# A change to a kernel

A Trainium2 kernel in raw Bass. Each change is traced through the code before it is run; then its result is given, and at the end why.

## The inputs

From the reference program:

~~~python
D_MODEL = 1024
BATCH = 1
SEQ = 256
DEPTH = 1
CHUNK = 64
EPS = 1e-6
N_BRANCH = 2
CONV_DIM = D_MODEL
CONV_WIDTH = 3
SSM_EXPAND = 2
D_SSM = SSM_EXPAND * D_MODEL
SSM_HEAD_DIM = 64
SSM_HEADS = D_SSM // SSM_HEAD_DIM
SSM_GROUPS = 8
SSM_STATE = 128
SSM_CONV_WIDTH = 4
SSM_CONV_DIM = D_SSM + 2 * SSM_GROUPS * SSM_STATE
DT_MIN = 1e-3
DT_MAX = 1e-1
D_FF = 4 * D_MODEL
N_MOD = 6
HEAD_DIM = 64
FOX_HEADS = 8
DIFF_HEADS = 4
FOX_WIDTH = FOX_HEADS * HEAD_DIM
DIFF_WIDTH = DIFF_HEADS * 2 * HEAD_DIM
MIX_WIDTH = FOX_WIDTH + DIFF_WIDTH
IN_WIDTH = 3 * FOX_WIDTH + FOX_HEADS + 3 * DIFF_WIDTH
D_FF_2 = ((8 * D_MODEL // 3 + 255) // 256) * 256
BLOCK_Q = 128
_drawn_inputs = setup_inputs
def setup_inputs(seed=0):
    out = dict(first_inputs(seed))
    for name, value in second_inputs(seed + 1).items():
        if name != "x":
            out[name + "_2"] = value
    return out
def setup_inputs(seed=0):
    import zlib
    import numpy as np
    out = dict(_drawn_inputs(seed))
    spreads = {}
    factors = {'ssm_conv_b': 8.0,
     'd_skip': 7.037,
     'ssm_norm_w': 3.275,
     'ln1_g_2': 8.0,
     'ln2_g_2': 8.0,
     'b_f_2': 8.0,
     'fox_qk_g_2': 8.0,
     'diff_qk_g_2': 8.0,
     'diff_lam_2': 3.197,
     'diff_norm_g_2': 26.428}
    for name, (base, spread) in spreads.items():
        noise = np.random.default_rng([zlib.crc32(name.encode()), seed]).standard_normal(out[name].shape)
        drawn = base * np.exp(spread * noise) if base else spread * noise
        out[name] = __import__('jax').numpy.asarray(drawn.astype(out[name].dtype))
    for name, factor in factors.items():
        out[name] = (out[name] * factor).astype(out[name].dtype)
    return out
~~~

## The kernel

This version passes the check below. Parts that the changes do not touch are left out, as marked.

~~~python
from contextlib import ExitStack
import numpy as np
import concourse.bass as bass
from concourse import mybir
F32 = mybir.dt.float32
F32R = mybir.dt.float32r
I32 = mybir.dt.int32
ALU = mybir.AluOpType
ACT = mybir.ActivationFunctionType
AX_X = mybir.AxisListType.X
P = 128
T = 256
TT = T // P
# ... lines 14 to 19 left out
HEADS = 32
# ... lines 21 to 25 left out
NEG = -1.0e30
# ... lines 27 to 35 left out
    def __init__(self, kind, j, part, kts, cols, act, kt0=0, k=0, nk=1):
        self.kind, self.j, self.part, self.kts, self.cols = kind, j, part, kts, cols
# ... lines 38 to 47 left out
    def add(kind, j, w, r0, rows, c0, cols, act, kt0=0, k=0, nk=1):
# ... lines 49 to 78 left out
    for kind, j, c0 in (("dq", 0, 1544), ("dk", 0, 2056), ("fg", 0, 1536), ("dq", 1, 1800), ("dk", 1, 2312),
                        ("fq", 0, 0), ("fk", 0, 512), ("fq", 1, 256), ("fk", 1, 768),
                        ("dv", 0, 2568), ("dv", 1, 2824), ("fv", 0, 1024), ("fv", 1, 1280)):
# ... lines 82 to 99 left out
        if s.kind in ("xbc", "up", "dq", "o2", "gt") and s.j == 0:
# ... lines 101 to 155 left out
def build(nc, a, out):
# ... lines 157 to 159 left out
    for n, s in enumerate(steps):
        first.setdefault((s.kind, s.j, s.k), n)
    start_of = {}
    for n, s in enumerate(steps):
        start_of.setdefault(s.kind, n)
    QK_ORDER = [(s.kind, s.j) for s in steps if s.kind in ("dq", "dk", "fq", "fk")]
    X0, C0, Z0, I0 = (start_of[k] for k in ("xbc", "cc", "z", "dq"))
    SCAN0 = C0 + 1
    SOFT_AT = X0 + 5
    CUM_AT = SOFT_AT + 3
# ... lines 170 to 180 left out
    for m, n in enumerate(col_step):
        col_at.setdefault(n, []).append(m)
# ... lines 183 to 189 left out
    for k, kind in enumerate(("up", "gt")):
# ... lines 191 to 197 left out
    SETTLE_AT = {start_of["gs"] + 2: "M4", U0 + 6: "M1", G0 + 5: "M1"}
# ... lines 199 to 201 left out
    FG = start_of["fg"]
    FAR_AT = W0 + 2
    D_LAST = max(n for n in range(NS) if steps[n].kind == "dn")
# ... lines 205 to 214 stand in the diff
            stream.append(("col", m))
    with ExitStack() as ctx, ExitStack() as programs:
        def sb(name, shape, dt=F32, stack=ctx):
            return stack.enter_context(nc.sbuf_tensor(name, shape, dt))
# ... lines 219 to 224 left out
        S = Sems()
# ... lines 226 to 231 left out
        arena = ExitStack()
# ... lines 233 to 237 left out
        mc = sb("mc", [P, KB, T], F32, arena)
        arena.close()
        arena = ExitStack()
# ... lines 241 to 244 left out
        arena = ExitStack()
# ... lines 246 to 248 left out
        arena = ExitStack()
# ... lines 250 to 257 left out
        arena = ExitStack()
# ... lines 259 to 261 left out
        arena = ExitStack()
# ... lines 263 to 265 left out
        arena = ExitStack()
# ... lines 267 to 269 left out
        arena = ExitStack()
# ... lines 271 to 276 left out
        sb("arena", [P, 8 * KB * T + KB * NX])
# ... lines 278 to 287 left out
        tri = sb("tri", [P, T])
        mask_st = sb("mask_st", [P, P])
        mask_r = sb("mask_r", [P, P], F32R)
        ident_r = sb("ident_r", [P, P], F32R)
        pick = sb("pick", [P, HEADS], F32R)
# ... lines 293 to 299 left out
        cv = sb("cv", [P, 2, T])
        cct = sb("cct", [P, 2, T])
        gt = sb("gt", [P, 2, T])
        sq = sb("sq", [P, 4, T])
# ... lines 304 to 310 stand in the diff
        arena.close()
        maps = sb("maps", [P, 3 * 2 * 3 * P])
        seg, ex, sc = (maps[:, i * 6 * P:(i + 1) * 6 * P].rearrange("p (a b) -> p a b", b=3 * P) for i in range(3))
        colw = sb("colw", [P, 2, D])
# ... lines 315 to 320 left out
        EXS = [ex[:, 0, :], ex[:, 1, :], exb[:, :], qr[:, 0:3 * P]]
# ... lines 322 to 325 left out
        dta = sb("dta", [P, TT, 2 * HEADS])
        nac = sb("nac", [P, TT, HEADS])
# ... lines 328 to 334 left out
        M0, M1, M2, M3, M4 = (ctx.enter_context(nc.psum_tensor(f"m{i}", [P, 512], F32)) for i in range(5))
        Z_BANK = [(M1, "M1"), (M2, "M2"), (M3, "M3"), (M0, "M0")]
        BANK = {f"acc{i}": b for i, b in enumerate(acc)} | {"M0": M0, "M1": M1, "M2": M2, "M3": M3, "M4": M4}
        PV_BANK = ["M4"] * 4 + ["M4", "M1", "M2", "M0"]
# ... lines 339 to 348 left out
        def dest(i):
            for base, hi, lo, n0 in ((HID2, hidh, hidl, 0), (U4, uh, ul, 0), (MX, mxh, mxl, None), (U3, uh, ul, 0),
                                     (HID, hidh, hidl, 0), (U2, uh, ul, 0), (MG, ych, ycl, 0), (YS, ysh, ysl, 0),
                                     (YC, ych, ycl, 0), (U1, uh, ul, 0)):
                if i >= base:
                    b = i - base
                    if n0 is None:
                        b = (b + 4) % 8
                    return hi[:, b, :], lo[:, b, :]
        def operands(base):
            return {U1: (uh, ul), YC: (ych, ycl), YS: (ysh, ysl), MG: (ych, ycl), U2: (uh, ul), HID: (hidh, hidl),
                    U3: (uh, ul), MX: (mxh, mxl), U4: (uh, ul), HID2: (hidh, hidl)}[base]
        def raw_of(n):
            if n == 0:
                return first_w[:, :, :]
            return raw[:, (n - 1) % NRAW, 0:steps[n].kts, 0:steps[n].cols]
        def raw_name(n):
            return f"raw_in{(n - 1) % NRAW}" if n else "first_in"
# ... lines 367 to 373 stand in the diff
                return "qk_raw", NB * QK_ORDER.index((s.kind, s.j)) + nb + 1
            return {
                "fg": ("fg_z", 1), "xbc": ("conv_done", i + 1), "cc": ("cc_out", i + 1),
# ... lines 377 to 411 left out
        def first_late(n):
            return LATE.get(n, 1) % 2 == 0
# ... lines 414 to 416 left out
        for s_ in steps:
            unfinished.append(unfinished[-1] + (not s_.last))
# ... lines 419 to 425 left out
        def _(sp):
            sp.dma_start(cact[:, :], a["c_rows"][0:1, :].to_broadcast([P, D])).then_inc(S("c_in"), 16)
            sp.dma_start(par_all[:, :], a["params"]).then_inc(S("par_in"), 16)
            sp.dma_start(xT[:, :, :], a["x"].rearrange("p (k t) -> p k t", t=T)).then_inc(S("x_in"), 16)
            for item in stream:
                kind, n = item
# ... lines 432 to 437 stand in the diff
                        sp.wait_ge(S("col_sum"), n - 1)
                    sp.dma_start(colw[:, n % 2, :], a["ada_cols"][n]).then_inc(S(f"col_in{n % 2}"), 16)
                    continue
                if kind == "ada":
                    sp.dma_start(ada_w[:, n, :, :], a["ada_tiles"][n].rearrange("p (b k) -> p b k", k=D))\
                      .then_inc(S(f"ada_in{n}"), 16)
                    continue
                if kind == "dt":
                    sp.wait_ge(S("ada_sum"), NB * 7)
                    sp.dma_start(dt_raw[:, :, :], a["dt_w"].rearrange("p (k c) -> p k c", c=HEADS)).then_inc(S("dt_in"), 16)
                    continue
                if n - NRAW >= NAT:
                    sp.wait_ge(S("lo_ready"), n - NRAW - NAT + 1)
                    if n - NRAW in TAILS:
                        sp.wait_ge(S("lo_tail"), TAILS.index(n - NRAW) + 1)
                elif n - NRAW >= 1:
                    sp.wait_ge(S("acc_ready"), steps[n - NRAW].g + NB)
                s = steps[n]
                src = a["tiles"][s.tile] if s.full else a[f"rest{s.tile}"]
                sp.dma_start(raw_of(n), src.rearrange("p (k c) -> p k c", c=s.cols)).then_inc(S(raw_name(n)), 16)
            for b in range(KB):
                sp.wait_ge(S("x_ready"), 4 * KB + b + 1)
                sp.dma_start(out[:, b * T:(b + 1) * T], xT[:, b, :]).then_inc(S("out_done"), 16)
            sp.wait_ge(S("out_done"), 16 * KB)
        @block.gpsimd
        def _(pool):
            pool.memset(ident[:, :], 0.0).then_inc(S("pc"), 1)
            pool.memset(ones[:, :], 1.0).then_inc(S("pc"), 1)
            pool.memset(blk64[:, :], 0.0).then_inc(S("pc"), 1)
            pool.memset(tri[:, :], 1.0).then_inc(S("pc"), 1)
            pool.memset(mask_st[:, :], 0.0).then_inc(S("pc"), 1)
            pool.memset(mask_ts[:, :], 0.0).then_inc(S("pc"), 1)
            pool.memset(eps[:, 0:1], EPS).then_inc(S("pc"), 1)
            pool.memset(stg[:, :, 0:3], 0.0).then_inc(S("pc"), 1)
            distf = ex[:, 0, :]
            disti = ex[:, 1, :].bitcast(I32)
            pool.iota(disti[:, 0:P], pattern=[[1, P]], base=0, channel_multiplier=-1).then_inc(S("pc"), 1)
            pool.iota(disti[:, P:3 * P], pattern=[[1, T]], base=-P, channel_multiplier=-1).then_inc(S("pc"), 1)
            pool.wait_ge(S("pc"), 10)
            pool.affine_select(out=ident[:, :], in_=ident[:, :], compare_op=ALU.not_equal, fill=1.0, base=0,
                               pattern=[[-1, P]], channel_multiplier=1).then_inc(S("pc"), 1)
            for i, o in enumerate((0, HD)):
                pool.wait_ge(S("pc"), 11 + i)
                pool.memset(blk64[o:o + HD, o:o + HD], 1.0).then_inc(S("pc"), 1)
            pool.wait_ge(S("pc"), 13)
            pool.affine_select(out=tri[:, :], in_=tri[:, :], compare_op=ALU.is_ge, fill=0.0, base=0,
                               pattern=[[1, T]], channel_multiplier=-1).then_inc(S("pc"), 1)
            pool.affine_select(out=mask_st[:, :], in_=mask_st[:, :], compare_op=ALU.is_ge, fill=NEG, base=0,
                               pattern=[[1, P]], channel_multiplier=-1).then_inc(S("pc"), 1)
            pool.tensor_copy(distf, disti).then_inc(S("pc"), 1)
            pool.wait_ge(S("pc"), 16)
            for dst, src in ((mask_ts, mask_ts[:, :]), (dist_ts, distf)):
                pool.affine_select(out=dst[:, 0:P], in_=src[:, 0:P], compare_op=ALU.is_ge, fill=NEG, base=0,
                                   pattern=[[-1, P]], channel_multiplier=1).then_inc(S("pc"), 1)
                pool.affine_select(out=dst[:, P:3 * P], in_=src[:, P:3 * P], compare_op=ALU.is_ge, fill=NEG, base=P,
                                   pattern=[[-1, T]], channel_multiplier=1).then_inc(S("pc"), 1)
            pool.memset(eps[:, 1:2], EPS * EPS).then_inc(S("pc"), 1)
            pool.tensor_copy(mask_r[:, :], mask_st[:, :]).then_inc(S("pc"), 1)
            pool.tensor_copy(ident_r[:, :], ident[:, :]).then_inc(S("pc"), 1)
            pool.memset(eps_ones[:, :], EPS).then_inc(S("pc"), 1)
            pool.memset(mx[:, T:NX], 1.0).then_inc(S("pc"), 1)
# ... lines 499 to 508 stand in the diff
                for x in range(2 if n == 2 else 1):
                    k = square_at(n, b, x)
                    pool.wait_ge(S("xsq"), k + 1)
# ... lines 512 to 519 left out
            def lo_part(i):
                hi, lo = dest(i)
                pool.wait_ge(S("act_hi"), i + 1)
                pool.tensor_tensor(lo, uf[:, i, :] if i < YC else fr[:, i % NF, :], hi.bitcast(F32), ALU.subtract).then_inc(S("act_lo"), 1)
            def attn_slot(at):
                for c in PV_AT.get(at - 2, ()):
                    if c < 4:
                        lo_part(MX + c)
                for c in PV_AT.get(at, ()):
                    if c >= 4 and c % 2:
                        lo_part(MX + 4 + (c - 4) // 2)
            def gx_lo(norm, b):
# ... lines 532 to 534 left out
                if b == 0:
                    pool.wait_ge(S("sh_hi"), k + 1)
                    pool.tensor_tensor(gxl[:, :, T:NX], SH[norm].unsqueeze(2).to_broadcast([P, KB, 2]),
                                       gxh[:, :, T:NX].bitcast(F32), ALU.subtract)
                pool.tensor_tensor(gxl[:, b, 0:T], cct[:, b % 2, :], gxh[:, b, 0:T].bitcast(F32), ALU.subtract)\
                    .then_inc(S("gx_lo"), 1)
            pool.wait_ge(S("xroot"), 1)
            pool.wait_ge(S("ada_sum"), NB)
            for b in range(KB):
                pool.tensor_tensor(uf[:, b, :], xT[:, b, :], rt[:, 0, :], ALU.mult).then_inc(S("f_ready"), 1)
                if b:
                    lo_part(U1 + b - 1)
            lo_part(U1 + KB - 1)
            def split_tail(n):
                pool.wait_ge(S("lo_ready"), n - NAT + 1)
                hi, lo = (w[:, n % NHL, TAIL_KT:KB, :] for w in (w_hi, w_lo))
                pool.tensor_tensor(lo, raw_of(n)[:, TAIL_KT:KB, :], hi.bitcast(F32), ALU.subtract).then_inc(S("lo_tail"), 1)
            for n in range(NS):
                s = steps[n]
                if n + 2 in TAILS:
                    split_tail(n + 2)
                for nb in range(NB):
                    if split_late(n):
                        attn_slot(NB * (n - I0) + nb)
                    if s.kind == "cb":
                        lo_part(YC + NB * s.j + nb)
# ... lines 561 to 566 stand in the diff
                if 1 <= zs < 9:
                    k = 2 * (zs % 2)
                    pool.wait_ge(S("zsq"), NB * zs)
                    pool.tensor_tensor(sq[:, k, :], sq[:, k, :], sq[:, k + 1, :], ALU.add).then_inc(S("zpair"), 1)
# ... lines 571 to 597 left out
                if n == FG + 2:
                    pool.wait_ge(S("nlf_done"), 1)
                    pool.tensor_copy(fcum_t[2 * HEADS:P, :], ident[2 * HEADS:P, 0:1].to_broadcast([P - 2 * HEADS, 3 * P]))\
# ... lines 601 to 611 left out
        def _(act):
# ... lines 613 to 619 left out
            def hi_part(i, shift=None):
# ... lines 621 to 623 left out
                if shift is None:
                    act.activation(hi, x, ACT.Copy).then_inc(S("act_hi"), 1)
                else:
                    act.activation(hi, x, ACT.Identity, bias=shift)
                    act.activation(x, x, ACT.Identity, bias=shift).then_inc(S("act_hi"), 1)
# ... lines 629 to 645 left out
            def inverse_root(dst, sums, n, done):
                link(act.activation(dst, sums, ACT.Ln, bias=eps[:, 0:1], scale=1.0 / n))
                act.activation(dst, dst, ACT.Exp, scale=-0.5).then_inc(S(done), 1)
            def x_root(n):
                act.wait_ge(S("xsum_done"), SUMS[n])
                if n == 2:
                    link(act.activation(mx[:, 0:T], M3[:, T:2 * T], ACT.Ln, bias=eps[:, 1:2], scale=1.0 / D))
                    act.activation(mx[:, 0:T], mx[:, 0:T], ACT.Exp, scale=-0.5).then_inc(S("xroot"), 1)
# ... lines 654 to 677 left out
            def link(ins):
                chain[0] += 1
                ins.then_inc(S("act_chain"), 1)
                act.wait_ge(S("act_chain"), chain[0])
            def log1p_exp_parts(w, z, k):
                act.wait_ge(S(("dt_z", "fg_z")[k]), 1)
                link(act.activation(w[:, 0, :], z, ACT.Abs))
                act.activation(w[:, 1, :], w[:, 0, :], ACT.Exp, scale=-1.0).then_inc(S("sp_e"), 1)
                act.wait_ge(S("sp_w"), k + 1)
                act.activation(w[:, 3, :], w[:, 2, :], ACT.Ln).then_inc(S("sp_ln"), 1)
            act.wait_ge(S("pc"), N_FIRST)
# ... lines 689 to 696 left out
            act.activation(nega[:, :], hb[:, 1, :], ACT.Exp).then_inc(S("nega"), 1)
            act.wait_ge(S("lam_dots"), 1)
            act.activation(small[:, 4:6], small[:, 2:4], ACT.Exp).then_inc(S("lam_exp"), 1)
# ... lines 700 to 709 left out
            def attn_slot(at):
                if at in T_AT:
                    c = T_AT[at]
                    act.wait_ge(S("tr_done"), c + 1)
                    act.activation(pt[:, c, :], M3[:, 0:3 * P], ACT.Copy).then_inc(S("pt_done"), 1)
# ... lines 715 to 751 left out
            for n in range(NS):
# ... lines 753 to 755 left out
                if n == 1:
                    act.wait_ge(S("dt_in"), 16)
                    act.activation(dt_hi[:, :, :], dt_raw[:, :, :], ACT.Copy).then_inc(S("dt_hi"), 1)
# ... lines 759 to 771 left out
                if n - FAR_AT in range(4):
                    slope = 2.0 ** (-8.0 * (n - FAR_AT + 1) / 4)
                    act.activation(far[:, n - FAR_AT, :], dist_ts[:, :], ACT.Copy, scale=-slope).then_inc(S("far"), 1)
                for nb in range(NB):
                    bank = BANK[s.banks[nb]]
                    ps, free = bank[:, 0:T], S(drained(s, nb)[0])
# ... lines 778 to 797 left out
                    if s.kind == "cc":
                        if s.j:
                            act.wait_ge(S("cx_in"), NB * (s.j - 1) + nb + 1)
                        act.activation(cct[:, nb, :], ps, ACT.Copy).then_inc(free, 1)
                    if s.kind in ("gc", "gs"):
# ... lines 803 to 807 left out
                        act.activation(gt[:, nb, :], ps, ACT.Sigmoid).then_inc(free, 1)
                    if s.kind == "z":
# ... lines 810 to 814 left out
                        act.activation(gt[:, nb, :], ps, ACT.Silu).then_inc(free, 1)
                    if s.kind == "up":
# ... lines 817 to 819 left out
                        act.activation(gt[:, nb, :], ps, ACT.Relu, bias=drift).then_inc(S("relu"), 1)
                    if s.kind == "gt":
# ... lines 822 to 824 left out
                        act.activation(gt[:, nb, :], ps, ACT.Silu, bias=drift).then_inc(free, 1)
                    if s.kind in ("dq", "dk", "fq", "fk"):
# ... lines 827 to 830 left out
                        act.activation(qk[:, b, :], ps, ACT.Copy).then_inc(free, 1)
                    if s.kind in ("fv", "dv"):
                        o = (4 * (s.kind == "dv")) * P + s.j * CW
                        act.activation(v[:, nb, o:o + CW], ps, ACT.Copy).then_inc(free, 1)
# ... lines 835 to 849 left out
                    base = {"cb": YC, "so": MG, "up": HID, "u2": HID2}.get(s.kind)
                    if base is not None and s.last:
                        pending.append(base + NB * s.j + nb)
# ... lines 853 to 857 left out
                    q = NB * (n - SCAN0) + nb
                    if 0 <= q < HEADS:
                        if q % 4 == 0:
                            g = q // 4
                            act.wait_ge(S("scores"), g + 1)
                            if g == 0:
                                act.wait_ge(S("pc"), N_CONST)
                            if g >= 2:
                                act.wait_ge(S("mul_done"), 4 * (g - 1))
# ... lines 867 to 878 stand in the diff
                    if n == I0 and nb == 0:
                        split_hi(n + 2)
                    if split_late(n) and split_late(n + 1) and nb == 1:
# ... lines 882 to 884 left out
                    if n == 4 and nb == 0:
                        act.wait_ge(S("dt_mm"), 1)
                        act.activation(gt[0:HEADS, 0, :], M0[0:HEADS, 0:T], ACT.Copy).then_inc(S("dt_t"), 1)
                    if n == FG + 1 and nb == 0:
                        act.wait_ge(S("acc_ready"), steps[FG].g + NB)
                        act.activation(cv[0:8, 0, :], BANK[steps[FG].banks[0]][0:8, 0:T], ACT.Copy).then_inc(S("fg_t"), 1)
                    if n == FG + 3 and nb == 1:
                        act.wait_ge(S("fc_done"), 1)
                        act.activation(fcum_t[0:2 * HEADS, P:3 * P], M4[0:2 * HEADS, T:2 * T], ACT.Copy)\
# ... lines 894 to 900 stand in the diff
                    log1p_exp_parts(fgr[:, 1:6, :], fgr[:, 0, :], 1)
                if zs in (5, 9):
                    log_exp_table()
                    act.wait_ge(S("zsum_done"), zs - 1)
                    for bank, _ in Z_BANK[0:2] if zs == 5 else Z_BANK[2:4]:
                        inverse_root(bank[:, :], bank[:, :], 2 * P, "zroot")
# ... lines 907 to 920 left out
        def _(pe):
            free = {}
            def take(bank):
                if bank in free:
                    pe.wait_ge(S(free[bank][0]), free[bank][1])
            pe.wait_ge(S("pc"), N_FIRST)
            def x_sum_ahead():
                take("M4")
                take("M3")
                pe.wait_ge(S("sq_added"), added_at(2, KB - 2) + 1)
                pe.matmul(M4[:, 0:T], ones[:, :], rt[:, 0, :], start=True, stop=False)
                pe.matmul(M3[:, T:2 * T], eps_ones[:, :], rt[:, 0, :], start=True, stop=False)
                pe.wait_ge(S("sq_added"), added_at(2, KB - 2, 1) + 1)
                pe.matmul(M3[:, T:2 * T], ones[:, :], rt[:, 1, :], start=False, stop=False)
            def x_sum(n):
# ... lines 936 to 942 left out
                elif n == 2:
                    last, last_w = (sq[:, square_at(2, KB - 1, x) % 4, :] for x in range(2))
                    pe.wait_ge(S("xsq"), square_at(2, KB - 1) + 1)
                    pe.matmul(M3[:, T:2 * T], eps_ones[:, :], last, start=False, stop=False)
                    pe.wait_ge(S("xsq"), square_at(2, KB - 1, 1) + 1)
                    pe.matmul(M3[:, T:2 * T], ones[:, :], last_w, start=False, stop=True).then_inc(S("xsum_done"), 1)
# ... lines 949 to 962 left out
            pe.wait_ge(S("pc"), N_CONST)
            keep_busy(16)
            def first_part(n, nb, i):
                out_ = BANK[steps[n].banks[nb]][:, 0:T]
                if i == 0:
                    take(steps[n].banks[nb])
                    free[steps[n].banks[nb]] = drained(steps[n], nb)
# ... lines 970 to 975 left out
            def product_part(n, nb, i):
# ... lines 977 to 983 left out
                if s.k == 0 and i == 0:
                    take(s.banks[nb])
                    free[s.banks[nb]] = drained(s, nb) if n not in LATE else ("late_ready", NB * LATE[n] + nb + 1)
# ... lines 987 to 1019 left out
            def products(n, nb):
# ... lines 1021 to 1024 left out
                elif n in PAIRED:
# ... lines 1026 to 1030 left out
                elif size == 1:
# ... lines 1032 to 1056 left out
            def scan_slot(q):
                if q % 4 == 0 and q < HEADS:
                    g = q // 4
                    if g == 0:
                        pe.wait_ge(S("silu_done"), 32)
                    take("M3")
                    B, C = bct[:, g, :], bct[:, GROUPS + g, :]
# ... lines 1064 to 1080 stand in the diff
                    take("M4")
                    pair = ((h - 1, 0), (h, HD))
                    for w, o in pair:
                        pe.matmul(M4[o:o + HD, 0:T], xdt[:, 0, w * HD:(w + 1) * HD], EXS[w % 4][:, 0:T], start=True,
                                  stop=False)
                    for w, o in pair:
                        pe.matmul(M4[o:o + HD, P:T], xdt[:, 1, w * HD:(w + 1) * HD], EXS[w % 4][:, T:T + P], start=False,
                                  stop=True).then_inc(S("y_done"), 1)
                    free["M4"] = ("yadd_done", h // 2 + 1)
            def x_transpose(i):
                bank = ("M3", "M4")[i % 2]
                pe.wait_ge(S("silu_done"), 16 + i + 1)
                take(bank)
                b = (M3, M4)[i % 2]
# ... lines 1095 to 1097 left out
                free[bank] = ("xdt_done", i + 1)
            def attn_slot(at):
                if at in S_AT:
# ... lines 1101 to 1104 left out
                    elif p:
# ... lines 1106 to 1108 left out
                    if fox:
                        pe.wait_ge(S("fcum_done"), 2)
                        pe.wait_ge(S("fcum_zero"), 1)
                        for r, bank in enumerate((M1, M2)):
                            f = 2 * (p - 4) + r
                            pe.matmul(bank[:, 0:3 * P], pick[:, f:f + 1].to_broadcast([P, P]), fcum_t[:, :], start=True,
                                      stop=False)
                    for r, bank in ((0, M1), (HD, M2)):
                        pe.matmul(bank[:, 0:P], q[r:r + HD, 0:P], k[r:r + HD, 0:P], start=not fox, stop=not fox)
                    for r, bank in ((0, M1), (HD, M2)):
                        pe.matmul(bank[:, P:3 * P], q[r:r + HD, P:T], k[r:r + HD, :], start=not fox, stop=True)\
                          .then_inc(S("s_done"), 1)
                if at in T_AT:
# ... lines 1122 to 1130 left out
                    free["M3"] = ("pt_done", c + 1)
                group = PV_AT.get(at, ())
                if group:
# ... lines 1134 to 1145 left out
                    free[name] = ("o_copied", c + 1) if c < 4 else ("f_ready", MX + 4 + (c - 4) // 2 + 1)
                for c in PV_AT.get(at - 1, ()):
                    if c < 4:
# ... lines 1149 to 1151 left out
                        free["M0"] = ("oroot", c + 1)
            def z_sum(g):
                bank, name = Z_BANK[g // 2]
                if g % 2 == 0:
                    take(name)
                if g in (0, 2):
                    pe.wait_ge(S("exp_done"), HEADS)
                pe.wait_ge(S("zpair"), g + 1)
                pe.matmul(bank[:, g % 2 * T:(g % 2 + 1) * T], ones[:, :], sq[:, 2 * ((g + 1) % 2), :], start=True, stop=True)\
                  .then_inc(S("zsum_done"), 1)
                free[name] = ("f_ready", YS + 4 * (g // 2 + 1))
            jq = 0
            for n in range(NS):
                s = steps[n]
                for nb in range(NB):
# ... lines 1167 to 1169 left out
                    if n == CUM_AT and nb == 0:
                        pe.wait_ge(S("dta_done"), 1)
                        take("M3")
                        for t in range(TT):
                            o = M3[:, t * HEADS:(t + 1) * HEADS]
# ... lines 1175 to 1184 stand in the diff
                        x_transpose(slot - 18)
                    if 0 <= NB * (n - SCAN0) + nb < HEADS + 2:
                        scan_slot(NB * (n - SCAN0) + nb)
                    if nb == 0 and n and steps[n - 1].kind in ("dq", "dk", "fq", "fk"):
                        jq += 1
                        name, bank = Q_BANK(jq)
                        take(name)
                        pe.wait_ge(S("qsq"), NB * jq)
                        pe.matmul(bank[:, :], blk64[:, :], sq[:, 2:4, :].rearrange("p a b -> p (a b)"), start=True, stop=True)\
                          .then_inc(S("qsum_done"), 1)
                        free[name] = ("qsum_read", jq)
# ... lines 1196 to 1205 left out
                    if n == 5 and nb == 0:
# ... lines 1207 to 1211 left out
                        free["M0"] = ("dt_z", 1)
# ... lines 1213 to 1218 left out
                    if n == FG + 3 and nb == 1:
                        pe.wait_ge(S("nlf_done"), 1)
                        take("M4")
                        for t in range(TT):
                            o = M4[:, t * 8:(t + 1) * 8]
                            if t:
                                pe.matmul(o, ones[:, :], dta[:, 0, 0:8], start=True, stop=False)
                            pe.matmul(o, tri[:, 0:P], dta[:, t, 0:8], start=(t == 0), stop=True)
                        pe.matmul(M4[0:2 * HEADS, T:2 * T], dta[:, 0, :], tri[:, :], start=True, stop=False)
                        pe.matmul(M4[0:2 * HEADS, T + P:2 * T], dta[:, 1, :], tri[:, 0:P], start=False, stop=True)\
# ... lines 1229 to 1238 left out
        def _(dve):
            chain = [0]
            def link(ins):
                chain[0] += 1
                ins.then_inc(S("dve_chain"), 1)
                dve.wait_ge(S("dve_chain"), chain[0])
            def split_lo(n):
# ... lines 1246 to 1251 left out
                dve.tensor_tensor(lo, raw_, hi.bitcast(F32), ALU.subtract).then_inc(S("lo_ready"), 1)
# ... lines 1253 to 1256 left out
            def make_gain(n):
                ins = dve.scalar_tensor_tensor(gain[:, n, :], SCL[n], 1.0, LN[n], ALU.add, ALU.mult)
                if n == 3:
                    link(ins)
                    ins = dve.tensor_tensor(gain[:, 3, :], gain[:, 3, :], final_w, ALU.mult)
                ins.then_inc(S("gains"), 1)
            def x_norm(n, b0, b1):
# ... lines 1264 to 1267 left out
                for b in range(b0, b1):
                    i = NORM_U[m] + b
                    f = f_slot(i)
                    ins = dve.scalar_tensor_tensor(f, xT[:, b, :], gain[:, m, b:b + 1], mx[:, 0:T], ALU.mult, ALU.mult)
# ... lines 1272 to 1316 left out
            dve.wait_ge(S("pc"), N_CONST)
# ... lines 1318 to 1328 left out
            def attn_slot(at):
# ... lines 1330 to 1358 left out
                if at in S_AT:
                    for m in (2 * S_AT[at], 2 * S_AT[at] + 1):
                        b = m % 2
                        bank = (M1, M2)[b]
# ... lines 1363 to 1387 left out
            for n in range(NS):
# ... lines 1389 to 1406 left out
                for nb in range(NB):
                    bank = BANK[s.banks[nb]]
                    ps, free = bank[:, 0:T], S(drained(s, nb)[0])
# ... lines 1410 to 1420 left out
                    elif late is not None and not first_late(n):
# ... lines 1422 to 1426 left out
                        dve.tensor_tensor(stg[:, nb, 0:NX], bank[:, 0:NX], mx[:, :], ALU.mult).then_inc(S("late_ready"), 1)
                    if n == FG + 2 and nb == 0:
                        dve.wait_ge(S("fg_tr"), 1)
                        dve.tensor_tensor(fgr[:, 0, :].rearrange("p (t h) -> p t h", h=8),
                                          BANK[steps[FG].banks[0]][:, T:T + 16].rearrange("p (t h) -> p t h", h=8),
                                          bf.unsqueeze(1).to_broadcast([P, TT, 8]), ALU.add).then_inc(S("fg_z"), 1)
                    if s.kind == "xbc":
# ... lines 1434 to 1436 left out
                        for tap in (2, 1, 0):
                            o = 3 - tap
                            ins = dve.scalar_tensor_tensor(cv[:, i % 2, o:T], ps[:, 0:T - o],
                                                           ssm_w[:, 32 * tap + fb:32 * tap + fb + 1], cv[:, i % 2, o:T],
                                                           ALU.mult, ALU.add)
                            if tap:
                                link(ins)
                        ins.then_inc(free, 1)
                        if nb == 1 and n == 1:
                            dve.wait_ge(S("dt_hi"), 1)
                            dve.tensor_tensor(dt_lo[:, :, :], dt_raw[:, :, :], dt_hi[:, :, :].bitcast(F32), ALU.subtract)\
# ... lines 1448 to 1450 left out
                        if nb == 1 and n == 5:
                            dve.wait_ge(S("dt_tr"), 1)
                            dve.tensor_tensor(dtr[:, 0, :].rearrange("p (t h) -> p t h", h=HEADS),
                                              M0[:, T:T + TT * HEADS].rearrange("p (t h) -> p t h", h=HEADS),
                                              hb[:, 0, :].unsqueeze(1).to_broadcast([P, TT, HEADS]), ALU.add)\
                               .then_inc(S("dt_z"), 1)
                    slot = NB * (n - X0) + nb
                    if 18 <= slot < 34:
                        i = slot - 18
                        dve.wait_ge(S("xs_t"), i + 1)
                        dve.tensor_tensor(xdt[:, :, i * P:(i + 1) * P].rearrange("p t (h d) -> p t h d", d=HD),
                                          (M3, M4)[i % 2][:, 0:T].rearrange("p (t h d) -> p t h d", t=TT, d=HD),
                                          dt_sb[:, :, 2 * i:2 * i + 2].unsqueeze(3).to_broadcast([P, TT, 2, HD]),
                                          ALU.mult).then_inc(S("xdt_done"), 1)
                    if s.kind == "cx":
# ... lines 1466 to 1470 left out
                        dve.tensor_tensor(stg[:, nb, 3:T + 3], ps, cct[:, nb, :], ALU.mult).then_inc(free, 1)
                        dve.wait_ge(free, b + 1)
                        link(dve.tensor_scalar(cv[:, nb, :], stg[:, nb, 3:T + 3], conv_w[:, 16 + b:17 + b], None, ALU.mult))
                        link(dve.scalar_tensor_tensor(cv[:, nb, :], stg[:, nb, 2:T + 2], conv_w[:, 8 + b:9 + b],
# ... lines 1475 to 1480 left out
                        f = f_slot(i)
                        dve.wait_ge(S("cx_done"), NB * s.j + nb + 1)
                        dve.tensor_tensor(f, ps, cv[:, nb, :], ALU.mult).then_inc(S("f_ready"), 1)
# ... lines 1484 to 1489 stand in the diff
                        dve.wait_ge(S("gate"), 8 + NB * s.j + nb + 1)
                        dve.tensor_tensor(cv[:, nb, :], ps, gt[:, nb, :], ALU.mult).then_inc(S("gate_used"), 1)
                        dve.wait_ge(S("gate_used"), 8 + NB * s.j + nb + 1)
                        i = MG + NB * s.j + nb
                        dve.tensor_tensor(f_slot(i), cv[:, nb, :], mc[:, NB * s.j + nb, :], ALU.add)\
# ... lines 1495 to 1503 left out
                    if s.kind == "up":
                        i = HID + NB * s.j + nb
                        dve.wait_ge(S("relu"), NB * s.j + nb + 1)
                        if late is None:
# ... lines 1508 to 1512 left out
                    if s.kind == "u2":
# ... lines 1514 to 1516 left out
                        if late is None:
# ... lines 1518 to 1521 left out
                    q = NB * (n - SCAN0) + nb
# ... lines 1523 to 1527 left out
                    if nb == 1 and prev and prev.kind in ("dq", "dk", "fq", "fk"):
                        jq += 1
                        dve.wait_ge(S("qroot"), jq)
                        ins = dve.scalar_tensor_tensor(qt, Q_BANK(jq)[1][:, :], HD * EPS, qr, ALU.add, ALU.mult)
                        ins.then_inc(S("qsum_read"), 1)
                        dve.wait_ge(S("qsum_read"), jq)
                        link(dve.scalar_tensor_tensor(qt, qt, -0.5 / HD, qr, ALU.mult, ALU.mult))
                        link(dve.scalar_tensor_tensor(qr, qt, 1.5, qr, ALU.add, ALU.mult))
                        base, gcol = {"dq": (0, small[:, 7:8]), "dk": (4, qk_gain[:, 3:4]), "fq": (8, small[:, 6:7]),
                                      "fk": (12, qk_gain[:, 1:2])}[prev.kind]
                        for half in range(NB):
                            b = base + NB * prev.j + half
# ... lines 1540 to 1543 left out
                    if n == FG + 3 and nb == 1:
# ... lines 1545 to 1547 left out
                        low = fcum_t[HEADS:2 * HEADS, P:3 * P]
                        link(dve.tensor_tensor(low, M4[HEADS:2 * HEADS, T:2 * T], low.bitcast(F32), ALU.subtract))
                        dve.tensor_copy(fcum_t[0:2 * HEADS, 0:P], fcum_t[0:2 * HEADS, P:2 * P].bitcast(F32))\
                           .then_inc(S("fcum_done"), 1)
# ... lines 1552 to 1563 stand in the diff
                    link(dve.tensor_copy(flat(dt_sb), dtr[:, 5, :]))
                    for t in range(TT):
                        ins = dve.tensor_tensor(dta[:, t, :].rearrange("p (a h) -> p a h", h=HEADS),
                                                dt_sb[:, t, :].unsqueeze(1).to_broadcast([P, 2, HEADS]),
                                                nega[:, :].unsqueeze(1).to_broadcast([P, 2, HEADS]), ALU.mult)
                    ins.then_inc(S("dta_done"), 1)
                if n == FG + 2:
                    softplus(fgr[:, 1:6, :], fgr[:, 0, :], 1, -1.0)
                    link(dve.memset(dta[:, :, :], 0.0))
                    for o in (0, HEADS):
                        ins = dve.tensor_copy(dta[:, :, o:o + 8], fgr[:, 5, :].rearrange("p (t h) -> p t h", h=8))
# ... lines 1575 to 1596 left out
                for m in col_at.get(n - 1, ()):
# ... lines 1598 to 1634 left out
~~~

## The check

Each version is built for the chip and then run in the instruction-level simulator with its race detector on. The run must end, and the outputs must be finite and agree with the reference within bounds. A version can fail by a data race, a semaphore race, a deadlock, NaN or inf, wrong values, a read of memory that it has not written, or a refusal by the build. The simulator fills memory that was never written with NaN and refuses most reads of bytes that still belong to an earlier tile.

## Change 1, to the kernel above

~~~diff
--- before.py
+++ after.py
@@ -205,10 +205,23 @@
     PAIRED = {start_of["wo"]: KB - 2, first["so", 0, 0]: KB - 2, U0 + 2: N_AHEAD, G0 + 2: N_AHEAD}
     LO_NB = 1
     last_slots = range(NB * 13, NB * 13 + 3)
+    def row_slot(q):
+        return q % 8 if q < 24 else 4 + q % 4
+    def row_before(q):
+        return None if q < 8 else q - 8 if q < 24 else q - 4
+    row_use = [sum(row_slot(p) == row_slot(q) for p in range(q + 1)) for q in range(HEADS)]
+    rows_at = {}
+    for q in range(HEADS):
+        rows_at.setdefault(CUM_AT + 8 + q // 4 if q < 8 else SCAN0 + 2 + q // 2 if q < 24 else SCAN0 + 3 + q // 2, []).append(q)
+    cum_rows = nc.dram_tensor("cum_rows", (HEADS, T), F32).ap()
     stream = [("ada", 0), ("ada", 1), ("ada", 2), ("ada", 3), ("step", 0), ("ada", 4), ("ada", 5), ("step", 1),
               ("ada", 6), ("ada", 7), ("step", 2), ("step", 3), ("dt", 0)]
     for n in range(4, NS):
         stream.append(("step", n))
+        if n == CUM_AT + 7:
+            stream.append(("cum", 0))
+        for q in rows_at.get(n, ()):
+            stream.append(("row", q))
         if n - 4 == col_step[C2COL - 1] + 1:
             stream.append(("c2", 0))
         for m in col_at.get(n - 4, ()):
@@ -304,7 +317,7 @@
         rt = sb("rt", [P, 2, T])
         exb = sb("exb", [P, 3 * P])
         arena = ExitStack()
-        cum_t = sb("cum_t", [P, 3 * P], F32R, arena)
+        cum_r = sb("cum_r", [P, T], F32, arena)
         arena.close()
         arena = ExitStack()
         gxl = sb("gxl", [P, KB, NX], F32R, arena)
@@ -367,7 +380,7 @@
         def wait_raw(eng, n):
             eng.wait_ge(S(raw_name(n)), 16 * ((n - 1) // NRAW + 1) if n else 16)
         N_FIRST = 7
-        N_CONST = 29
+        N_CONST = 28
         def drained(s, nb):
             i = NB * s.j + nb
             if s.kind in ("dq", "dk", "fq", "fk"):
@@ -432,6 +445,18 @@
                 if kind == "c2":
                     sp.wait_ge(S("col_sum"), C2COL)
                     sp.dma_start(cact[:, :], a["c_rows"][1:2, :].to_broadcast([P, D])).then_inc(S("c2_in"), 16)
+                    continue
+                if kind == "cum":
+                    sp.wait_ge(S("cum_row"), 1)
+                    sp.dma_start(cum_rows, cum_r[0:HEADS, :]).then_inc(S("cum_out"), 16)
+                    continue
+                if kind == "row":
+                    if n == 0:
+                        sp.wait_ge(S("cum_out"), 16)
+                    if row_before(n) is not None:
+                        sp.wait_ge(S("exp_done"), row_before(n) + 1)
+                    sp.dma_start(mc[:, row_slot(n), :], cum_rows[n:n + 1, :].to_broadcast([P, T]))\
+                      .then_inc(S(f"row_in{row_slot(n)}"), 16)
                     continue
                 if kind == "col":
                     if n >= 2:
@@ -499,10 +524,8 @@
             pool.wait_ge(S("pc"), 25)
             none = ident[2 * HEADS:P, 0:1]
             pool.tensor_copy(pick[2 * HEADS:P, :], none.to_broadcast([P - 2 * HEADS, HEADS])).then_inc(S("pc"), 1)
-            pool.wait_ge(S("pc"), 26)
-            pool.tensor_copy(cum_t[2 * HEADS:P, :], none.to_broadcast([P - 2 * HEADS, 3 * P])).then_inc(S("pc"), 1)
             for i, o in enumerate((0, HEADS)):
-                pool.wait_ge(S("pc"), 27 + i)
+                pool.wait_ge(S("pc"), 26 + i)
                 pool.tensor_copy(pick[o:o + HEADS, :], ident[o:o + HEADS, o:o + HEADS]).then_inc(S("pc"), 1)
             pool.wait_ge(S("pc"), N_CONST)
             def add_squares(n, b):
@@ -561,6 +584,10 @@
                     q = NB * (n - SCAN0) + nb
                     if 0 <= q < HEADS:
                         pool.wait_ge(S("exp_done"), q + 1)
+                        ends = EXS[q % 4].rearrange("p (a b) -> p a b", b=P)[:, 0:3:2, :]
+                        pool.affine_select(out=ends, in_=ends, compare_op=ALU.is_ge, fill=0.0, base=0,
+                                           pattern=[[0, 2], [1, P]], channel_multiplier=-1).then_inc(S("causal"), 1)
+                        pool.wait_ge(S("causal"), q + 1)
                         pool.wait_ge(S("sc_done"), q // 4 + 1)
                         pool.tensor_tensor(EXS[q % 4], EXS[q % 4], sc[:, q // 4 % 2, :], ALU.mult).then_inc(S("mul_done"), 1)
                 zs = n - Z0
@@ -867,12 +894,12 @@
                             act.activation(sc[:, g % 2, :], M3[:, 0:3 * P], ACT.Copy).then_inc(S("sc_done"), 1)
                         if q == 0:
                             act.wait_ge(S("nac_done"), 1)
-                        act.wait_ge(S("bc_done"), q + 1)
+                        act.wait_ge(S(f"row_in{row_slot(q)}"), 16 * row_use[q])
                         if q >= 4:
                             act.wait_ge(S("y_done"), q - 3)
-                        bank = (M1, M2)[q % 2]
-                        act.activation(EXS[q % 4][:, 0:T], bank[:, 0:T], ACT.Exp, bias=nac[:, 0, q:q + 1])
-                        act.activation(EXS[q % 4][:, T:T + P], bank[:, T:T + P], ACT.Exp, bias=nac[:, 1, q:q + 1])\
+                        row = mc[:, row_slot(q), :]
+                        act.activation(EXS[q % 4][:, 0:T], row, ACT.Exp, bias=nac[:, 0, q:q + 1])
+                        act.activation(EXS[q % 4][:, T:T + P], row[:, P:T], ACT.Exp, bias=nac[:, 1, q:q + 1])\
                            .then_inc(S("exp_done"), 1)
                     if split_late(n):
                         attn_slot(NB * (n - I0) + nb)
@@ -894,7 +921,7 @@
                            .then_inc(S("fcum_hi"), 1)
                     if n == CUM_AT and nb == 0:
                         act.wait_ge(S("ac_done"), 1)
-                        act.activation(cum_t[0:2 * HEADS, 0:T], M3[0:2 * HEADS, T:2 * T], ACT.Copy).then_inc(S("cum_hi"), 1)
+                        act.activation(cum_r[0:HEADS, :], M3[0:HEADS, T:2 * T], ACT.Copy).then_inc(S("cum_row"), 1)
                 if n == SOFT_AT:
                     log1p_exp_parts(dtr[:, 1:6, :], dtr[:, 0, :], 0)
                 if n == FG + 2:
@@ -1064,17 +1091,6 @@
                     pe.matmul(M3[:, 0:T], B[:, 0:P], C, start=True, stop=True)
                     pe.matmul(M3[:, T:T + P], B[:, P:T], C[:, P:T], start=True, stop=True).then_inc(S("scores"), 1)
                     free["M3"] = ("sc_done", g + 1)
-                if q < HEADS:
-                    bank = (M1, M2)[q % 2]
-                    if q == 0:
-                        pe.wait_ge(S("cum_done"), 1)
-                    if q >= 2:
-                        pe.wait_ge(S("exp_done"), q - 1)
-                    pe.matmul(bank[:, 0:3 * P], pick[:, q:q + 1].to_broadcast([P, P]), cum_t[:, :], start=True,
-                              stop=False)
-                    pe.matmul(bank[:, 0:3 * P].rearrange("p (a b) -> p a b", b=P)[:, 0:3:2, :], ident_r[:, :],
-                              mask_r[:, :].unsqueeze(1).to_broadcast([P, 2, P]), start=False, stop=True)\
-                      .then_inc(S("bc_done"), 1)
                 h = q - 2
                 if 0 <= h < HEADS and h % 2:
                     pe.wait_ge(S("mul_done"), h + 1)
@@ -1175,10 +1191,10 @@
                             if t:
                                 pe.matmul(o, ones[:, :], dta[:, 0, 0:HEADS], start=True, stop=False)
                             pe.matmul(o, tri[:, 0:P], dta[:, t, 0:HEADS], start=(t == 0), stop=True)
-                        pe.matmul(M3[0:2 * HEADS, T:2 * T], dta[:, 0, :], tri[:, :], start=True, stop=False)
-                        pe.matmul(M3[0:2 * HEADS, T + P:2 * T], dta[:, 1, :], tri[:, 0:P], start=False, stop=True)\
+                        pe.matmul(M3[0:HEADS, T:2 * T], dta[:, 0, 0:HEADS], tri[:, :], start=True, stop=False)
+                        pe.matmul(M3[0:HEADS, T + P:2 * T], dta[:, 1, 0:HEADS], tri[:, 0:P], start=False, stop=True)\
                           .then_inc(S("ac_done"), 1)
-                        free["M3"] = ("cum_done", 1)
+                        free["M3"] = ("nac_done", 1)
                     zs = n - Z0
                     slot = NB * (n - X0) + nb
                     if 18 <= slot < 34:
@@ -1484,6 +1500,10 @@
                     if s.kind == "co":
                         ready()
                         dve.wait_ge(S("gate"), NB * s.j + nb + 1)
+                        if s.j == 0:
+                            dve.wait_ge(S("exp_done"), 20)
+                        elif s.j == 2:
+                            dve.wait_ge(S("exp_done"), HEADS)
                         dve.tensor_tensor(mc[:, NB * s.j + nb, :], ps, gt[:, nb, :], ALU.mult).then_inc(S("gate_used"), 1)
                     if s.kind == "so" and s.last:
                         ready()
@@ -1552,12 +1572,9 @@
                     if split_late(n) and n != I0 + 1 and nb == LO_NB:
                         split_lo(n + 2)
                     if n == CUM_AT and nb == 0:
-                        dve.wait_ge(S("cum_hi"), 1)
+                        dve.wait_ge(S("cum_row"), 1)
                         dve.tensor_scalar(nac[:, :, :].rearrange("p a b -> p (a b)"), M3[:, 0:TT * HEADS], -1.0, None,
                                           ALU.mult).then_inc(S("nac_done"), 1)
-                        low = cum_t[HEADS:2 * HEADS, 0:T]
-                        link(dve.tensor_tensor(low, M3[HEADS:2 * HEADS, T:2 * T], low.bitcast(F32), ALU.subtract))
-                        dve.tensor_copy(cum_t[0:2 * HEADS, T:3 * P], cum_t[0:2 * HEADS, P:T].bitcast(F32)).then_inc(S("cum_done"), 1)
                 if n == SOFT_AT:
                     softplus(dtr[:, 1:6, :], dtr[:, 0, :], 0, 1.0)
                     flat = lambda t_: t_[:, :, :].rearrange("p a b -> p (a b)")
~~~

### Trace

**Step 1: hunks in order.**
1. Setup adds `row_slot`, `row_before`, `row_use`, `rows_at`, DRAM `cum_rows` (32 x 256 fp32), and stream items "cum" and "row".
2. `cum_t` [P,384] F32R becomes `cum_r` [P,256] F32.
3. `N_CONST` goes 29 to 28.
4. SP writes `cum_r` to `cum_rows`, then broadcasts rows into `mc[:, slot, :]`. Semaphores: `cum_row`, `cum_out`, `row_in0..7`.
5. Pool drops the `cum_t` fill and renumbers the `pick` waits.
6. Pool adds `affine_select` on blocks 0 and 2 of `EXS[q % 4]`, semaphore `causal`.
7. ScalarE exp reads `mc` rows, not M1/M2.
8. ScalarE copies cumulative sums to `cum_r`.
9. PE loses the broadcast and mask matmuls.
10. PE cumulative matmuls shrink to 32 partitions; M3 is freed by `nac_done`.
11. DVE "co" gets `exp_done` waits.
12. DVE drops the low half and `cum_done`.

**Step 2: the `pc` count.** Eight memsets and two iotas give 10. The `ident` select gives 11, the two `blk64` memsets 13, `tri`, `mask_st` and `distf` 16, four selects 20, then five instructions 25. The first `pick` copy gives 26. The loop waits 26 and 27 and ends at 28, which equals `N_CONST`.

**Step 3: row slots.** For q=0..23 the slot is q%8; for q=24..31 it is 4+q%4. Slot 0 holds 0, 8, 16. Slot 4 holds 4, 12, 20, 24, 28, so `row_use` runs 1..5 and the waits are 16, 32, 48, 64, 80. Before row 12 SP waits `exp_done` 5, which is head 4. Before row 24 it waits 21, which is head 20, the previous user of slot 4. Row 31 (slot 7) waits 28, head 27. Each slot has one DMA in flight on its own semaphore, so no foreign increment can satisfy a wait. This agrees with the Trainium skill's page on DMA, which asks for one semaphore per in-flight slot.

**Step 4: DRAM round trip.** Can row 0 read `cum_rows` before it lands? The queue does not order it, but `sp.wait_ge(S("cum_out"), 16)` precedes row 0, and later rows are issued after it. `cum_r` is written by ScalarE with `cum_row` and SP waits for that. It covers partitions 0:32, exactly the rows stored.

**Step 5: M3 hand-back.** PE posts `ac_done`; ScalarE reads M3 and posts `cum_row`; DVE waits `cum_row`, reads M3 and posts `nac_done`. PE's next `take("M3")` waits for `nac_done`, which implies both reads. No two engines share the bank. In the 32-partition matmuls the second, with `start=False`, lands on columns whose bits the first has set, so it adds.

**Step 6: co against rows.** co j=0 writes slots 0 and 1, j=1 writes 2 and 3. The last rows there are 16..19, and `exp_done` 20 covers head 19. j=2 and j=3 write slots 4..7 after `exp_done` 32. Data is safe. Could DVE block its own `yadd_done`? Head 31 exponentiates at SCAN0+15 and needs `y_done` 28, hence earlier additions only. The step table is left out; two-slot `cv` and `gt` suggest cc/cx/cb triples and gc/co pairs, placing co j=2 no earlier than SCAN0+16. That closes only on an inferred schedule.

**Step 7: SP stream.** Rows 0..3 follow the load of CUM_AT+8, rows 4..7 that of CUM_AT+9. Row 8 follows step SCAN0+6 and waits for head 0, produced at step SCAN0. Row 31 follows SCAN0+18 and waits for head 27, produced at SCAN0+13. It is consumed at SCAN0+15, so the load of SCAN0+18 must be issued before that. Its gate is the split of step SCAN0+18-NRAW; `NRAW` is left out, but an ordinary ring of several buffers permits it. No cycle is visible.

**Step 8: early writes to `mc`.** `mc` shares the arena, and its first write moves from co to soon after CUM_AT. Its aliases are in lines left out, so neither overlap nor safety can be shown.

**Step 9: EXS ownership.** The removed `bc_done` also held ScalarE back. `scores` g+1 at q%4==0 remains, and that follows `silu_done` 32. Reuse is guarded by `y_done` q-3, so head q-4 has been read. Pool waits `exp_done`, selects, posts `causal`, waits q+1, then multiplies. PE waits `mul_done`. The order is complete.

**Step 10: layout of the mask.** EXS blocks are (s 0..127, t 0..127), (s 0..127, t 128..255), (s 128..255, t 128..255). The view `[:, 0:3:2, :]` picks the two diagonal blocks. The value t-p >= 0 keeps t >= s, as the old mask did. All operands are in SBUF, legal for Pool.

**Step 11: what exp sees now.** The old PE matmul added `mask_r` (-1e30) before the exponential, so the anti-causal half became exp(-1e30)=0. The new line is `act.activation(EXS[q % 4][:, 0:T], row, ACT.Exp, bias=nac[:, 0, q:q + 1])`, with no mask ahead of it. The argument is cum_t - cum_s. For the causal half to decay, the steps must be negative, so for t < s the argument is positive. At s=127, t=0 it is the sum of 127 values of dt times the decay rate. fp32 exp overflows above about 88.7, so a mean product above 0.70 suffices. The base range `DT_MAX` = 0.1 with a rate of 8 gives 0.8, or about 102, before the projection added to dt raises it further. The draw of the rates is left out; usual rates reach 16, giving about 203. With 32 heads, an overflow in one is very likely.

**Step 12: does the select hide it?** `affine_select` replaces rather than multiplies, so +inf would become 0 and final outputs could be right. But ScalarE writes +inf into EXS first, and Pool reads it. The Trainium skill on ScalarE says +Inf input has a special result and speaks of exp overflowing far positive, without any clamp to a finite number. An inf on the way is thus produced, and the check names inf as a failure.

**Step 13: remaining places.** `cum_r` is smaller than `cum_t`. Semaphores grow by eight net; the present total cannot be formed. The row DMA uses the same broadcast form as `c_rows`.

**Step 14: weighing.** Ordering closes on the printed lines except for the hidden arena aliases and step table. The strongest fault is the unmasked exponential, met in the first scan head with fast decay, on every schedule. The forecast is inf on the way. The main doubt is the size of the decay sums and whether an inf later replaced by the select is tolerated.

Verdict before the run: it produces NaN or inf (chance of passing: 40 in 100).

### Result

The version produced NaN or inf.

~~~text
NonfiniteError: dt.float32@mc_set+512:[[2048, 128], [1, 256]]_acted has 3695 nonfinite elements, 11.2762451171875%
~~~

## Trying a fix

Steps 11 and 12 found this fault. Offset 512 in `mc`, whose rows hold 2048 elements, is slot 2, so the activation is a scan exponential. Of its 32768 results, 3695 are nonfinite, which is 11.276%. The repair must bound the argument before `ACT.Exp`.

~~~diff
--- before.py
+++ after.py
@@ -899,7 +899,8 @@
                             act.wait_ge(S("y_done"), q - 3)
                         row = mc[:, row_slot(q), :]
-                        act.activation(EXS[q % 4][:, 0:T], row, ACT.Exp, bias=nac[:, 0, q:q + 1])
-                        act.activation(EXS[q % 4][:, T:T + P], row[:, P:T], ACT.Exp, bias=nac[:, 1, q:q + 1])\
-                           .then_inc(S("exp_done"), 1)
+                        act.activation(EXS[q % 4][:, 0:T], row, ACT.Relu, bias=nac[:, 0, q:q + 1], scale=-1.0)
+                        link(act.activation(EXS[q % 4][:, T:T + P], row[:, P:T], ACT.Relu, bias=nac[:, 1, q:q + 1],
+                                            scale=-1.0))
+                        act.activation(EXS[q % 4], EXS[q % 4], ACT.Exp, scale=-1.0).then_inc(S("exp_done"), 1)
                     if split_late(n):
                         attn_slot(NB * (n - I0) + nb)
@@ -1574,5 +1575,5 @@
                     if n == CUM_AT and nb == 0:
                         dve.wait_ge(S("cum_row"), 1)
-                        dve.tensor_scalar(nac[:, :, :].rearrange("p a b -> p (a b)"), M3[:, 0:TT * HEADS], -1.0, None,
+                        dve.tensor_scalar(nac[:, :, :].rearrange("p a b -> p (a b)"), M3[:, 0:TT * HEADS], 1.0, None,
                                           ALU.mult).then_inc(S("nac_done"), 1)
                 if n == SOFT_AT:
~~~

`ACT.Relu` now yields max(cum_s - cum_t, 0), and the exponential of its negative stays at or below 1. Causal entries keep their decay; the others become at most 1 and the select clears them. `link` orders the in-place read, and `exp_done` still follows both reads of the row. The new risks are a left-out use of `nac` with its old sign, and the arena aliases of `mc`, which the inf may have hidden. No new buffer or cross-engine wait appears. Chance of passing: 70 in 100.

The patched version passed the check.

The run confirms that capping the argument at 0 removes the inf, and that the new sign of `nac` agrees with its left-out uses, if any; the patched version was not run on a chip. The patch cures the fault and keeps the row DMAs and the Pool select. It adds one activation per head, with a `link` wait between the passes. The printed lines show no other place to mend.

## Why change 1 failed

The deciding rule is that an activation's result must be finite even where a later instruction overwrites it; it comes from the message and the check. Before the change, PE added `mask_r` in PSUM ahead of the exponential, so the anti-causal half reached `ACT.Exp` as a large negative number.

On a chip the select would likely replace every inf with 0 before the multiply, so only the checker objects. That is not run.

The trace in hindsight. Step 11 decided it: no mask precedes exp, and t < s gives a positive argument. Recounted: 88.7/127 is 0.70, 0.8 x 127 is about 102, and 1.6 x 127 is about 203. The `pc` total of 28, the slot 4 uses 4, 12, 20, 24, 28, and the net eight semaphores also hold.

One sentence of step 12 is false: it says that the Trainium skill on ScalarE speaks of no clamp, but that page lists clamping out-of-range inputs to ±max among the profile's work. The page therefore does not by itself promise an inf for a large finite argument; the simulator's message shows one.

The result settles both doubts of step 14: the decay sums are large enough, and an inf later overwritten still fails. Steps 6 and 7 rested on an inferred step table and `NRAW`, and step 8 on unprinted aliases, which the failing run left open. The patched version keeps the early row writes into `mc`, the slot layout and the stream order as the change made them, and it passes, so none of the three hid a fault that the check finds.

To carry over. When a causal mask moves from before an exponential to after it, evaluate the exponent on the masked-out side: a later fill of 0 does not stop exp from producing inf first.
